# A change to a kernel

A Trainium2 kernel in raw Bass. Each change is traced through the code before it is run; then its result is given, and at the end why.

## The inputs

From the reference program:

~~~python
D_MODEL = 1024
BATCH = 1
SEQ = 512
DEPTH = 2
GRID_W = 64
CTX_LEN = 256
NORM_EPS = 1e-6
ROPE_BASE = 10000.0
N_MOD = 6
MLA_HEADS = 8
MLA_Q_LORA = 384
MLA_KV_LORA = 256
MLA_NOPE = 64
MLA_ROPE = 32
MLA_V = 64
MLA_WIDTH = MLA_HEADS * MLA_V
MLA_SCALE = (MLA_NOPE + MLA_ROPE) ** -0.5
ATTN_Q_BLOCK = 128
POOL_WINDOWS = (2, 4, 8, 16)
POOL_GROUPS = 4
POOL_GROUP_DIM = 128
POOL_WIDTH = POOL_GROUPS * POOL_GROUP_DIM
SWA_Q_HEADS = 8
SWA_KV_HEADS = 2
SWA_HEAD_DIM = 64
SWA_WINDOW = 128
SWA_BLOCK = 128
SWA_WIDTH = SWA_Q_HEADS * SWA_HEAD_DIM
SWA_SCALE = SWA_HEAD_DIM ** -0.5
N_BRANCHES = 3
IN_SPLITS = (MLA_Q_LORA, MLA_KV_LORA, MLA_ROPE, POOL_WIDTH, SWA_Q_HEADS * SWA_HEAD_DIM, SWA_KV_HEADS * SWA_HEAD_DIM, SWA_KV_HEADS * SWA_HEAD_DIM, N_BRANCHES * D_MODEL)
IN_OFFSETS = tuple(sum(IN_SPLITS[:j]) for j in range(len(IN_SPLITS) + 1))
IN_WIDTH = IN_OFFSETS[-1]
N_EXPERTS = 64
TOP_K = 8
N_GROUPS = 8
TOPK_GROUPS = 4
D_EXPERT = 256
D_SHARED = 256
~~~

The reference program's inputs, by name, type and shape:

~~~text
x: float32 [1, 512, 1024]
c: float32 [1, 1024]
ctx: float32 [1, 256, 1024]
c_ctx: float32 [1024]
w_mod: float32 [2, 1024, 6144]
b_mod: float32 [2, 6144]
g_mix: float32 [2, 1024]
g_ffn: float32 [2, 1024]
w_in: float32 [2, 1024, 5024]
g_mla_q: float32 [2, 384]
g_mla_kv: float32 [2, 256]
w_mla_uq: float32 [2, 384, 768]
w_mla_ukv: float32 [2, 256, 1024]
w_pool: float32 [2, 4, 128, 128]
pool_scale: float32 [2, 512]
swa_sink: float32 [2, 8]
w_br_mla: float32 [2, 512, 1024]
w_br_pool: float32 [2, 512, 1024]
w_br_swa: float32 [2, 512, 1024]
w_out: float32 [2, 1024, 1024]
w_router: float32 [2, 1024, 64]
router_bias: float32 [2, 64]
w_exp_gate: float32 [2, 64, 1024, 256]
w_exp_up: float32 [2, 64, 1024, 256]
w_exp_down: float32 [2, 64, 256, 1024]
w_sh_gate: float32 [2, 1024, 256]
w_sh_up: float32 [2, 1024, 256]
w_sh_down: float32 [2, 256, 1024]
g_final: float32 [1024]
~~~

## The kernel

This version passes the check below. Parts that the changes do not touch are left out, as marked.

~~~python
from contextlib import ExitStack
import concourse.bass as bass
from concourse import mybir
F32, F32R, BF16, I32 = mybir.dt.float32, mybir.dt.float32r, mybir.dt.bfloat16, mybir.dt.int32
ALU, ACT, AX = mybir.AluOpType, mybir.ActivationFunctionType, mybir.AxisListType
P = 128
D, DEPTH, SEQ, CTX = 1024, 2, 512, 256
DK = D // P
TOK = CTX + SEQ
NT, CT = TOK // P, CTX // P
EPS = 1e-6
QL, KVL, ROPE, POOLW, SWQ, SWKV = 384, 256, 32, 512, 512, 128
OFF_CQ, OFF_CKV, OFF_U, OFF_QS, OFF_KS, OFF_G = 0, 384, 672, 1184, 1696, 1952
HEADS, NOPE, VD, HD = 8, 64, 64, 64
# ... lines 15 to 30 left out
NVEC = 73
# ... lines 32 to 40 left out
def active(l):
    return list(range(NT)) if l < DEPTH - 1 else list(range(CT, NT))
# ... lines 43 to 46 left out
class Job:
    def __init__(self, kind, args, drain, slot, fill, count):
        self.kind, self.args, self.drain, self.slot, self.fill, self.count = kind, args, drain, slot, fill, count
def make_plan():
    jobs, names, panels = [], {}, []
    counts = {"act": 0, "dve": 0}
    def add(kind, *args, drain=None, panel=None):
        if drain is None:
            jobs.append(Job(kind, args, None, None, None, None))
            return
        counts[drain] += 1
        n = counts["act"] + counts["dve"]
        job = Job(kind, args, drain, (n - 1) % 3, n, counts[drain])
        jobs.append(job)
        names[(kind,) + args] = job
        for p in (panel if isinstance(panel, list) else [panel] if panel else []):
            if not panels or all(q[0] != p for q in panels):
                panels.append([p, job])
            for q in panels:
                if q[0] == p:
                    q[1] = job
    def modulation(l, p, *between):
        add("modr", l, p, drain="act", panel=("mod", l, p))
        for kind, args, kw in between:
# ... lines 71 to 79 left out
    def attention(l, br):
        items = [(t, h) for t in active(l) for h in range(HEADS)]
        late = []
        stacked = [("stack", l)] if br == "s" else None
        add("S", l, br, 0, drain="act" if br == "m" else "dve", panel=stacked)
        for i in range(len(items) + 2):
            if l == 0 and i in {"m": (3, 8, 13, 17), "s": (16,)}[br]:
                more_modulation()
            if i + 1 < len(items):
# ... lines 89 to 99 stand in the diff
    add("cvec", drain="act")
    for l in range(DEPTH):
        add("vec", l, drain="dve")
    for p in range(4):
        modulation(0, p)
    for l in range(DEPTH):
        A = active(l)
# ... lines 107 to 127 left out
        add("ks", l, drain="act", panel=("ks", l))
        add("vs", l, drain="act", panel=("ks", l))
# ... lines 130 to 152 left out
        for which in ("gt1", "A2", "B2"):
# ... lines 154 to 178 left out
def build(nc, x, c, ctx, c_ctx, w_mod, b_mod, g_mix, g_ffn, w_in, g_mla_q, g_mla_kv, w_mla_uq, w_mla_ukv, w_pool,
# ... lines 180 to 188 left out
    with ExitStack() as stack:
        def sb(name, n, dt=F32, rows=P):
            return stack.enter_context(nc.sbuf_tensor(name, [rows, n], dt))
        def sem(name):
            return stack.enter_context(nc.semaphore(name))
# ... lines 194 to 199 left out
        HT = region("region_h", 6144)
        Q = region("region_q", 6144)
        K = region("region_k", 6336)
        VY = region("region_v", 6144)
        C = region("region_c", 4608)
# ... lines 205 to 210 left out
        ident = cst("ident")
# ... lines 212 to 216 left out
        AB = sb("AB", DEPTH * 32)
        ssq, rstd = sb("ssq", 8), sb("rstd", 8)
        zero = sb("zero", 256)
        scores = sb("scores", NT * E)
        key = sb("key", 3 * E)
        over = sb("over", E * (MAXB - 1))
        best = sb("best", 8)
        place = sb("place", NT * 8, I32)
        choices = sb("choices", NT * 8, I32)
        rt = sb("rt", 6 * E)
        rsm = sb("rsm", 64)
        Mb = sb("Mb", NT * E, BF16)
        onesb, trib = sb("onesb", P, BF16), sb("trib", P, BF16)
        nbb, Gb = sb("nbb", 2, BF16), sb("Gb", TABN, BF16)
        endc = sb("endc", 16)
        tab = sb("tab", 2 * TABN + 8, I32, 1)
        idx_in, idx_out = sb("idx_in", 4, I32), sb("idx_out", 2, I32)
# ... lines 234 to 240 stand in the diff
            ("region_x", 6144), ("region_q", 6144), ("region_h", 6144), ("region_v", 6144), ("region_c", 4608),
            ("ring", RING * SLOT)))
        h_hi = XA_r.rearrange("p (k n) -> p k n", k=DK)
        h_lo = HT_r.rearrange("p (k n) -> p k n", k=DK)
        y_hi, y_lo = ({b: v.rearrange("p (c n) -> p c n", c=4) for b, v in parts.items()} for parts in (
# ... lines 246 to 250 left out
        XT = XA[:].rearrange("p (t d) -> p t d", t=NT)
# ... lines 252 to 257 left out
        def modrow(l, p):
            return VY[:, 4096:4608] if (l, p) < (0, 7) else C[:, 4096:4608]
# ... lines 260 to 264 left out
        QT = Q[:].rearrange("p (h n) -> p h n", h=HEADS)
        KT = K[:, 0:6144].rearrange("p (h n) -> p h n", h=HEADS)
        V = VY[:, 0:3072].rearrange("p (t n) -> p t n", t=NT)
        Ym = VY[:, 3072:6144].rearrange("p (c n) -> p c n", c=4)
        cs_m = VY[:, 3072:4096].rearrange("p (a n) -> p a n", a=2)
        cs_s = VY[:, 0:1024].rearrange("p (a n) -> p a n", a=2)
        Ys = VY[:, 0:3072].rearrange("p (c n) -> p c n", c=4)
# ... lines 272 to 279 stand in the diff
        VS = K[:, 5568:6336].rearrange("p (t n) -> p t n", t=NT)
        U = K[:, 0:4 * UW].rearrange("p (c n) -> p c n", c=4)
        UT = K[:, 4 * UW:6 * UW].rearrange("p (c n) -> p c n", c=2)
        MG = K[:, 0:6144].rearrange("p (k n) -> p k n", k=DK)
        SG = C[:, 0:1536].rearrange("p (a n) -> p a n", a=2)
        mtmp = C[:, 1536:3072].rearrange("p (a n) -> p a n", a=2)
# ... lines 286 to 288 left out
        fb = C[:, 0:2048].rearrange("p (a n) -> p a n", a=2)
        junk = C[:, 2048:3072]
        otmp = C[:, 3072:4096]
# ... lines 292 to 304 left out
        PS = stack.enter_context(nc.psum_tensor("ps", [P, 4096], F32))
        slot = [PS[:, 1024 * i:1024 * i + 1024] for i in range(3)]
        OB = [PS[:, 3072:3584], PS[:, 3584:4096]]
# ... lines 308 to 310 left out
        s_con, s_vec, s_mask = sem("s_con"), sem("s_vec"), sem("s_mask")
        s_vecs = [sem(f"s_vecs{l}") for l in range(DEPTH)]
        s_panel = [sem(f"s_panel{i}") for i in range(RING)]
        filled = sem("filled")
        drained = {"act": sem("drained_act"), "dve": sem("drained_dve")}
        s_x, s_xs, s_xr = sem("s_x"), sem("s_xs"), sem("s_xr")
        s_csm, s_css = sem("s_csm"), sem("s_css")
        ssq_ready, var_ready, rstd_ready, xn_ready = sem("ssq_ready"), sem("var_ready"), sem("rstd_ready"), sem("xn_ready")
# ... lines 319 to 325 stand in the diff
        piece_high, piece_low = sem("piece_high"), sem("piece_low")
        q_stacked, k_stacked = [sem("q_high"), sem("q_low")], [sem("k_high"), sem("k_low")]
        u_zero, pooled = sem("u_zero"), sem("pooled")
        x_new, f_ready, s_h = sem("x_new"), sem("f_ready"), [sem("s_h0"), sem("s_h1")]
        w_ready, s_w = sem("w_ready"), [sem("s_w0"), sem("s_w1")]
        sh_silu, sh_ready, s_sh = sem("sh_silu"), sem("sh_ready"), [sem("s_sh0"), sem("s_sh1")]
        setup_dve, s_zero, tab_ready = sem("setup_dve"), sem("s_zero"), sem("tab_ready")
        s_turns = sem("s_turns")
        cT_zero = sem("cT_zero")
        s_row, s_hz, s_acc1, sink_neg = sem("s_row"), sem("s_hz"), sem("s_acc1"), sem("sink_neg")
        s_comb, combined, s_out = [sem(f"s_comb{i}") for i in range(NT)], sem("combined"), sem("s_out")
        s_gfin, fin_ready = sem("s_gfin"), sem("fin_ready")
        loops_done, layer_done = sem("loops_done"), sem("layer_done")
        L = [{n: sem(f"{n}_{l}") for n in ("wgu0", "wgu1", "wgu2", "wgu3", "wdn0", "wdn1", "wdn2", "wdn3",
# ... lines 340 to 343 left out
        s_choice, s_empty, placed = sem("s_choice"), sem("s_empty"), sem("placed")
        chain = {e: [sem(f"chain_{e}"), 0] for e in ("act", "dve", "pool")}
        def step(e, eng, ins):
            chain[e][1] += 1
            ins.then_inc(chain[e][0], 1)
            eng.wait_ge(chain[e][0], chain[e][1])
        def after(eng, *name):
            j = names[name]
            eng.wait_ge(drained[j.drain], j.count)
        def full(l, kind):
            return l < DEPTH - 1 or kind in ("ckv", "kr", "ks")
        def pview(ps, everything, rows=P):
# ... lines 356 to 367 left out
        def key_tiles(l, br, i):
            return [k // P + j for _, k, n in attn(l, br, i)[3] for j in range(n // P)]
        def exp_no(l, i):
            return (HEADS * NT if l else 0) + i + 1
        def tile_no(l, br, t):
            return (2 * NT if l else 0) + (len(active(l)) if br == "s" else 0) + active(l).index(t)
# ... lines 374 to 433 left out
        def _(sp):
# ... lines 435 to 487 left out
            def load_panel(n):
                key, _ = panels[n]
                if n >= RING:
                    sp.wait_ge(filled, panels[n - RING][1].fill)
                for at, ks, src in panel_parts(key):
                    w = src.shape[2]
                    dst = ring[:, SLOT * (n % RING) + at:SLOT * (n % RING) + at + ks * w]
                    sp.dma_start(dst.rearrange("p (k n) -> p k n", k=ks), src).then_inc(s_panel[n % RING], 16)
# ... lines 496 to 507 left out
            for l in range(DEPTH):
# ... lines 509 to 512 left out
                sp.wait_ge(filled, names["yT", l, "m", NT - 1].fill)
                sp.dma_start(cs_s, rope_swa).then_inc(s_css, 16)
                load_until(("wo", l, 1))
                sp.wait_ge(filled, names["b", l, 3, 2, 1].fill)
# ... lines 517 to 526 left out
                sp.wait_ge(filled, names["o", l, A[-1]].fill)
# ... lines 528 to 549 left out
                sp.wait_ge(filled, names["sd", l, A[-1]].fill)
# ... lines 551 to 580 left out
        def _(pe):
            mm = nc.tensor.matmul
# ... lines 583 to 594 left out
            def project3(o, stationary, moving):
                for k, ((wh, wl), (xh, xl)) in enumerate(zip(stationary, moving)):
                    mm(o, wh, xh, start=k == 0, stop=False)
                    mm(o, wh, xl, start=False, stop=False)
                    last = mm(o, wl, xh, start=False, stop=k == len(stationary) - 1)
# ... lines 600 to 602 left out
            def weights2(l, what, col, n):
                i0, per = {"ks": (0, 2), "qs": (4, 1), "u": (12, 1)}[what]
                pe.wait_ge(piece_low, PIECES * l + {"ks": 4, "qs": 12, "u": 20}[what])
                out_ = []
                for k in range(DK):
                    _, at, high = split_piece(l, i0 + k // per)
                    c = 256 * (k % 2) * (per - 1) + col
                    out_.append((high[:, c:c + n], ring_r[:, at + c:at + c + n]))
                return out_
            def turn(ps, tiles):
# ... lines 613 to 619 stand in the diff
                n_blocks = pe.value_load(tab[0:1, 2 * TABN:2 * TABN + 1], min_val=1, max_val=max_blocks(l))
                def turn_tokens(s, gathered):
                    pe.wait_ge(sl[f"gat{s}"], gathered)
                    v = xg[s][:, 0:D].rearrange("s (p k) -> s k p", k=DK)
                    turn(m_tr, [(k * P, v[:, k, :]) for k in range(DK)]).then_inc(sl["tr_done"], 1)
                def gate_up(w, turns, n):
# ... lines 626 to 629 left out
                    for k in range(DK):
                        last = mm(m_gu[s], xgT[:, s, k, :], wgu[w][:, :, k, :], start=k == 0, stop=k == DK - 1)
                    last.then_inc(sl["gu_done"], 1)
                def turn_hidden(s, n):
                    pe.wait_ge(sl["h_ready"], n + 1)
                    hv = hb[:, s, :].rearrange("s (p c) -> s c p", c=2)
                    turn(m_h, [(cc * P, hv[:, cc, :]) for cc in range(2)]).then_inc(sl["hT_done"], 1)
# ... lines 637 to 662 left out
            for job in jobs:
                kind, a = job.kind, job.args
                if job.drain:
                    ps = slot[job.slot]
                    if len(fills) >= 3:
                        pe.wait_ge(drained[fills[-3].drain], fills[-3].count)
# ... lines 669 to 737 left out
                elif kind == "S":
# ... lines 739 to 753 left out
                    for at, key, n in parts:
                        if br == "m":
                            last = mm(ps[:, at:at + n], QT[0:96, h, t * P:t * P + P], KT[0:96, h, key:key + n], start=True, stop=True)
                            continue
                        for low in range(2):
                            last = mm(ps[:, at:at + n], QQ[:, h, t * P:t * P + P], keys2(l)[:, low, h // 4, key:key + n],
                                      start=low == 0, stop=low == 1)
                elif kind == "T":
                    l, br, i = a
                    if br == "m":
                        after(pe, "S", l, br, i)
                    else:
                        pe.wait_ge(exp_ready, exp_no(l, i))
                    n = len(key_tiles(l, br, i))
                    last = turn(ps, [(j * P, Pb[:, i % 2, j * P:j * P + P]) for j in range(n)])
# ... lines 769 to 791 stand in the diff
                    src = QS[a[1] % 2] if kind == "qsp" else KS
                    last = mm(ps[:, 0:SEQ], cst("perm16"), src[:, CTX:TOK], start=True, stop=True)
                elif kind == "vs":
                    w = weights2(a[0], "ks", SWKV, SWKV)
                    for t in range(NT):
# ... lines 797 to 810 left out
                elif kind in ("g", "b"):
                    l, n2, b, cc = a
                    buf = panel(("merge", l, n2, b))
                    if kind == "g":
# ... lines 815 to 818 left out
                        for k0, piece in gate_weights(i):
                            for k in range(piece.shape[1] // 256):
                                lo = at + 256 * (k0 + k)
                                w.append((piece[:, 256 * k + cc * P:256 * k + cc * P + P], ring_r[:, lo:lo + P]))
                        for col, tok, n in [(0, 0, TOK // 2), (512, TOK // 2, TOK // 2)] if full(l, kind) else [(0, CTX, SEQ)]:
                            last = project3(ps[:, col:col + n], w, rows2(tok, n))
# ... lines 825 to 831 stand in the diff
                        pe.wait_ge(y_low, 8 * l + 4 * b)
                        pe.wait_ge(w_low, GATE_PANELS * l + gate_panel(l, n2, b) + 1)
                        at = SLOT * (panel_no["merge", l, n2, b] % RING) + cc * P
                        w = [(ring_r[:, at + 3072 + 256 * k:at + 3072 + 256 * k + P],
                              ring_r[:, at + 2048 + 256 * k:at + 2048 + 256 * k + P]) for k in range(4)]
# ... lines 837 to 839 left out
                elif kind == "bc":
                    l, which, s = a
                    pe.wait_ge(setup_dve, 2 * l + 2)
                    for k in range(DK):
                        last = mm(ps[:, k * P:k * P + P], column(l, which, s, k).broadcast_to([P, P]), ident,
# ... lines 845 to 902 left out
                elif kind == "moe":
                    for before in fills[-3:]:
                        pe.wait_ge(drained[before.drain], before.count)
                    moe(a[0])
                    loop_end(pe)
                if job.drain:
                    last.then_inc(filled, 1)
        @block.scalar
        def _(act):
            A_ = nc.scalar.activation
            def copy(o, i):
                return A_(o, i, ACT.Copy)
            def copy_scaled(o, i, factor):
                return A_(o, i, ACT.Copy, scale=factor)
            def moe(l):
# ... lines 918 to 920 left out
                def tokens(s, count):
                    act.wait_ge(sl["tr_done"], count)
                    copy(xgT[:, s, 0:4, :], m_tr[:, 0:512].rearrange("p (k s) -> p k s", k=4)).then_inc(sl["xgT_a"], 1)
                def silu(s, count):
                    act.wait_ge(sl["gu_done"], count)
# ... lines 926 to 930 left out
                with act.Fori(0, max_turns(l) // UNROLL) as m:
                    with act.If(UNROLL * m < n_blocks):
                        for r in range(UNROLL):
                            n, s = UNROLL * m + r + 1, (r + 1) % 2
                            with act.If(n < n_blocks):
                                silu(s, n + 1)
                            with act.If(n + 1 < n_blocks):
                                tokens(1 - s, n + 2)
                            with act.If(n <= n_blocks):
# ... lines 940 to 945 stand in the diff
                    act.wait_ge(filled, names["yT", l, "s", NT - 1].fill)
                for k0, piece in gate_weights(i):
                    ins = copy(piece, ring[:, at + 256 * k0:at + 256 * k0 + piece.shape[1]])
                if gate_key(l, i)[3]:
                    ins = copy(ring_r[:, at + 3072:at + 4096], ring[:, at + 2048:at + 3072])
                ins.then_inc(w_high, 1)
            for job in jobs:
                kind, a, ps = job.kind, job.args, slot[job.slot] if job.drain else None
# ... lines 954 to 959 stand in the diff
                        ins = A_(HT[:, t * D:t * D + D], XT[:, t, :], ACT.Square, accum_out=ssq[:, t:t + 1])
                    ins.then_inc(ssq_ready, 1)
                    act.wait_ge(var_ready, norm_no(l, 0))
                    A_(rstd[:, 0:NT], ssq[:, 0:NT], ACT.Sqrt).then_inc(rstd_ready, 1)
                if kind == "pm" and a[1] == 0:
                    weights_high(l, 0)
                if mine:
                    act.wait_ge(filled, job.fill)
# ... lines 968 to 970 left out
                elif kind == "modr":
                    last = copy(modrow(*a), ps[:, 0:512])
                elif kind == "h" and mine:
# ... lines 974 to 994 left out
                elif kind == "krp":
                    act.wait_ge(roped, roped_no(l, "k"))
                    for h in range(HEADS):
                        ins = copy(KT[64:96, h, :], kr)
                    ins.then_inc(rope_copied, 1)
# ... lines 1000 to 1002 left out
                elif kind == "qrp":
                    j = a[1]
                    act.wait_ge(roped, roped_no(l, j))
                    for h in range(4 * j, 4 * j + 4):
                        ins = copy(sview(QT[64:96, h, :], full(l, kind)),
                                   sview(qr[32 * (h % 4):32 * (h % 4) + 32, j, :], full(l, kind)))
                    ins.then_inc(rope_copied, 1)
# ... lines 1010 to 1016 left out
                elif kind == "S":
# ... lines 1018 to 1020 left out
                    g = tile_no(l, br, t)
                    if br == "m":
                        act.wait_ge(max_ready, max_no(l, i))
                    else:
                        after(act, "S", l, br, i)
                    if br == "m":
                        last = A_(Pb[:, i % 2, 0:w], ps[:, 0:w], ACT.Exp, scale=-1.0, bias=nb[:, 8 * (g % 2) + h:8 * (g % 2) + h + 1],
                                  accum_out=den[:, 8 * (g % 2) + h:8 * (g % 2) + h + 1])
                    else:
                        A_(Pb[:, i % 2, 0:w], Pb[:, i % 2, 0:w], ACT.Exp, scale=-1.0, bias=nb[:, 8 * (g % 2) + h:8 * (g % 2) + h + 1],
                           accum_out=den[:, 8 * (g % 2) + h:8 * (g % 2) + h + 1]).then_inc(exp_ready, 1)
                        if h == HEADS - 1:
# ... lines 1033 to 1044 stand in the diff
                    last = A_(sview(QS[a[1] % 2], full(l, kind)), pview(ps, full(l, kind)), ACT.Copy, scale=-SWA_SCALE)
                elif kind == "ks":
                    last = copy(sview(KS, True), pview(ps, True))
                elif kind == "qsp":
                    act.wait_ge(roped, 8 * l + 5 + a[1])
                    for h in (2 * a[1], 2 * a[1] + 1):
                        r, _ = halves(h)
                        copy(sview(QQ[r:r + 64, h, :], full(l, "qs")), sview(QS[a[1] % 2][r:r + 64, :], full(l, "qs")))\
                            .then_inc(q_stacked[0], 1)
                    if a[1] == 3:
                        act.wait_ge(filled, panels[panel_no["stack", l] - RING][1].fill)
                        for kv in range(2):
                            for r in (64 * kv, 64 - 64 * kv):
                                copy(keys2(l)[r:r + 64, 0, kv, :], KS[64 * kv:64 * kv + 64, :]).then_inc(k_stacked[0], 1)
                elif kind == "vs":
                    last = copy(VS, ps[:, 0:TOK].rearrange("p (t n) -> p t n", t=NT))
                elif kind == "u":
                    if a[1] == 0:
                        act.wait_ge(u_zero, l + 1)
                    last = copy(U[:, a[1], UL:UL + SEQ], ps[:, 0:SEQ])
                    if l < DEPTH - 1:
                        last = copy(U[:, a[1], UC:UC + CTX], ps[:, 512:512 + CTX])
                elif kind == "g":
                    i = gate_no(*a[1:])
                    if i >= 2:
                        after(act, "b", l, *gate_args(i - 2))
                    ev = full(l, kind)
# ... lines 1072 to 1077 stand in the diff
                    if a[3] == 0 and i + 1 < GATE_PANELS:
                        weights_high(l, i + 1)
                elif kind == "bc":
                    if a[1] == "gt2":
                        after(act, "o", l, active(l)[-1])
                    last = copy(BC[a[1], a[2]], ps)
                elif kind == "o":
                    n = active(l).index(a[1])
                    after(act, "o", l, a[1])
# ... lines 1087 to 1089 left out
                elif kind == "f":
                    last = copy(hT[:, :, a[1] * P:a[1] * P + P], ps.rearrange("p (k n) -> p k n", k=DK))
                elif kind == "r":
                    last = A_(scores[:, a[1] * E:a[1] * E + E], ps[:, 0:E], ACT.Sigmoid)
                elif kind == "sg":
                    n = active(l).index(a[1])
                    act.wait_ge(filled, job.fill)
# ... lines 1097 to 1128 left out
                if last is not None:
                    last.then_inc(drained["act"], 1)
                if kind == "S" and a[1] == "m" and a[2] in HALF:
                    k = HALF.index(a[2])
                    copy(h_hi[:, k, :], hT[:, k, :]).then_inc(h_high, 1)
                for i in split_now(kind, a) if kind != "qsp" else ():
                    key, at, high = split_piece(l, i)
                    loaded(act, key)
                    if i == 4:
                        act.wait_ge(filled, panels[panel_no["qs_high", l] - RING][1].fill)
                    elif i == 12:
                        act.wait_ge(filled, names["yT", l, "m", NT - 1].fill)
                    copy(high, ring[:, at:at + 512]).then_inc(piece_high, 1)
        @block.vector
        def _(dve):
            vec = nc.vector
            tt, ts, stt = vec.tensor_tensor, vec.tensor_scalar, vec.scalar_tensor_tensor
            def link(ins):
                step("dve", dve, ins)
            def rotate(rows, ps, tables, br, n_rows=P):
                lat, tmp = rows[:, CTX:TOK], tmp_rope[br][0:n_rows, 0:SEQ]
                tt(tmp, ps[0:n_rows, 0:SEQ], tables[0:n_rows, 1, :], ALU.mult)
                ins = tt(lat, lat, tables[0:n_rows, 0, :], ALU.mult)
                link(ins)
                return tt(lat, lat, tmp, ALU.add)
            def weights_low(l, i):
                at = SLOT * (panel_no[gate_key(l, i)] % RING)
                dve.wait_ge(w_high, GATE_PANELS * l + i + 1)
                for k0, piece in gate_weights(i):
                    a, b = at + 256 * k0, at + 256 * k0 + piece.shape[1]
                    ins = tt(ring_r[:, a:b], ring[:, a:b], piece, ALU.subtract)
                if gate_key(l, i)[3]:
                    a, b, c = at + 2048, at + 3072, at + 4096
                    ins = tt(ring_r[:, a:b], ring[:, a:b], ring_r[:, b:c], ALU.subtract)
                ins.then_inc(w_low, 1)
# ... lines 1164 to 1166 left out
            def route(l, t):
# ... lines 1168 to 1175 left out
                for g in range(GROUPS):
                    ins = vec.max(g8[:, g, :], sel[:, 8 * g:8 * g + 8])
# ... lines 1178 to 1201 left out
                ts(Wt[:, n % 2, :], t3, inv, ROUTED, ALU.mult, ALU.mult).then_inc(w_ready, 1)
            def place_tokens(l, t, ps):
# ... lines 1204 to 1210 left out
                vec.tensor_reduce(b, past, AX.X, ALU.add).then_inc(drained["dve"], 1)
                dve.wait_ge(drained["dve"], names["pos", l, t].count)
# ... lines 1213 to 1216 left out
            def moe(l):
                sl = L[l]
                n_blocks = dve.value_load(tab[0:1, 2 * TABN:2 * TABN + 1], min_val=1, max_val=max_blocks(l))
                def tokens(s, count):
                    dve.wait_ge(sl["tr_done"], count)
                    vec.tensor_copy(xgT[:, s, 4:8, :], m_tr[:, 512:1024].rearrange("p (k s) -> p k s", k=4))\
                        .then_inc(sl["xgT_b"], 1)
                def hidden(s, w, n):
                    e = dve.value_load(tab[0:1, bass.ds(n, 1)], min_val=0, max_val=E - 1)
                    dve.wait_ge(sl["silu_done"], n + 1)
                    stt(hb[:, s, :], s1[:, s, :], xg[w][:, bass.ds(e + D, 1)], m_gu[s][:, DE:2 * DE],
                        ALU.mult, ALU.mult).then_inc(sl["h_ready"], 1)
                def turned_hidden(s, n):
                    dve.wait_ge(sl["hT_done"], n + 1)
                    vec.tensor_copy(hTb[:, s, :], m_h).then_inc(sl["hT_ev"], 1)
# ... lines 1232 to 1238 left out
                with dve.Fori(0, max_turns(l) // UNROLL) as m:
                    with dve.If(UNROLL * m < n_blocks):
                        for r in range(UNROLL):
# ... lines 1242 to 1246 left out
                            with dve.If(n <= n_blocks):
                                dve.wait_ge(sl["dn_done"], n)
                                dve.wait_ge(sl[f"scat{1 - s}"], 16 * (UNROLL // 2 * m + r // 2 + 1))
                                vec.tensor_copy(yb[:, 1 - s, 512:1024], m_y[:, 512:1024]).then_inc(sl["y_b"], 1)
                            with dve.If(n < n_blocks):
                                turned_hidden(s, n)
            def combine(l):
# ... lines 1254 to 1266 left out
                for i, t in enumerate(A):
# ... lines 1268 to 1270 left out
                    tt(XT[:, t, :], XT[:, t, :], a[:, 0, :], ALU.add).then_inc(combined, 1)
# ... lines 1272 to 1274 left out
            vec.memset(cT[:], 0.0).then_inc(cT_zero, 1)
# ... lines 1276 to 1278 left out
            vec.memset(zero[:], 0.0).then_inc(s_zero, 1)
            for job in jobs:
                kind, a, ps = job.kind, job.args, slot[job.slot] if job.drain else None
                mine = job.drain == "dve"
                l = a[0] if a else 0
                last = None
                if kind == "mod" and a == (0, 0):
# ... lines 1286 to 1288 left out
                    for t in range(NT):
                        ts(XN[:, t, :], XT[:, t, :], rstd[:, t:t + 1], None, ALU.mult).then_inc(xn_ready, 1)
# ... lines 1291 to 1298 left out
                if mine:
                    dve.wait_ge(filled, job.fill)
# ... lines 1301 to 1306 left out
                elif kind == "mod":
# ... lines 1308 to 1313 left out
                    if a[1] in (3, 11):
                        last.then_inc(drained["dve"], 1)
                        last = None
                        dve.wait_ge(drained["dve"], job.count)
                        i, g, m = (0, V_GM, 1) if a[1] == 3 else (1, V_GF, 4)
                        gain = vecT[:, l * NVEC + g:l * NVEC + g + DK].unsqueeze(2).broadcast_to([P, DK, 2])
                        ins = stt(AB[:, l * 32 + 16 * i:l * 32 + 16 * i + 16].rearrange("p (k s) -> p k s", s=2),
                                  modT[:, l * 96 + 16 * m:l * 96 + 16 * m + 16].rearrange("p (k s) -> p k s", s=2),
                                  1.0, gain, ALU.add, ALU.mult)
                        ins.then_inc(setup_dve, 1)
# ... lines 1324 to 1330 left out
                elif kind in ("rq", "rk"):
# ... lines 1332 to 1334 left out
                    ts(v, pview(ps, ev), 1.0 / (KVL if i else QL), EPS, ALU.mult, ALU.add).then_inc(drained["dve"], 1)
                    dve.wait_ge(drained["dve"], job.count)
                    vec.reciprocal(v, v).then_inc(rms_rec, 1)
                    dve.wait_ge(rms_sqrt, 2 * l + 2 - i)
                    n, buf, g0 = (2, ckvT, V_GKV) if i else (3, cqT, V_GQ)
                    for k in range(n):
                        y = sview(buf[:, k, :], ev)
                        ins = stt(y, y, vecT[:, l * NVEC + g0 + k:l * NVEC + g0 + k + 1], v, ALU.mult, ALU.mult)
                    ins.then_inc(cn_ready, 1)
# ... lines 1344 to 1350 left out
                elif kind in ("qsp", "ksp"):
# ... lines 1352 to 1355 left out
                    if kind == "qsp":
                        dve.sem_inc(drained["dve"], 1)
# ... lines 1358 to 1376 left out
                elif kind == "S":
# ... lines 1378 to 1381 left out
                    dve.wait_ge(filled, job.fill)
                    b1 = nb[:, 8 * (g % 2) + h:8 * (g % 2) + h + 1]
                    if br == "m":
                        vec.tensor_reduce(b1, ps[:, 0:w], AX.X, ALU.min).then_inc(max_ready, 1)
                    else:
# ... lines 1387 to 1392 left out
                        ns = sink[:, (2 * l + 1) * HEADS + h:(2 * l + 1) * HEADS + h + 1]
                        vec.tensor_tensor_reduce(Pb[:, i % 2, 0:w], ps[:, at:at + w], band, 1.0, ns, ALU.add, ALU.min,
                                                 b1).then_inc(drained["dve"], 1)
                        if h == HEADS - 1:
                            dve.wait_ge(drained["dve"], job.count)
                            tt(nb[:, 16 + 8 * (g % 2):24 + 8 * (g % 2)], nb[:, 8 * (g % 2):8 * (g % 2) + 8],
# ... lines 1399 to 1406 stand in the diff
                    dve.wait_ge(o_full, g + 1)
                    d8, r8 = den[:, 8 * (g % 2):8 * (g % 2) + 8], rden[:, 8 * (g % 2):8 * (g % 2) + 8]
                    if br == "s":
# ... lines 1410 to 1417 stand in the diff
                    last = ts(Yp[:, g, CTX:TOK], ps[:, 0:SEQ], sc, None, ALU.mult)
                    if l < DEPTH - 1:
                        last = ts(Yp[:, g, 0:CTX], ps[:, 512:512 + CTX], sc, None, ALU.mult)
                elif kind == "b":
                    _, n2, b, cc = a
                    i = gate_no(n2, b, cc)
                    after(dve, "g", *a)
                    ev = full(l, kind)
                    gate, mrow = sview(SG[:, i % 2, :], ev), sview(MG[:, 2 * n2 + cc, :], ev)
                    if b == 0:
                        last = tt(mrow, gate, pview(ps, ev), ALU.mult)
# ... lines 1429 to 1433 left out
                    if cc == 0 and i + 1 < GATE_PANELS:
                        last.then_inc(drained["dve"], 1)
                        last = None
                        weights_low(l, i + 1)
                elif kind == "o":
# ... lines 1439 to 1448 left out
                    tt(XT[:, t, :], XT[:, t, :], otmp, ALU.add).then_inc(drained["dve"], 1)
# ... lines 1450 to 1457 left out
                    tt(fr, fr, BC["B2", s], ALU.add).then_inc(f_ready, 1)
# ... lines 1459 to 1478 left out
                elif kind == "tab":
# ... lines 1480 to 1485 left out
                    last.then_inc(drained["dve"], 1)
                    last = None
                    dve.wait_ge(drained["dve"], job.count)
# ... lines 1489 to 1493 left out
                if last is not None:
                    last.then_inc(drained["dve"], 1)
                elif kind in ("krp", "qrp", "ksp"):
                    dve.sem_inc(drained["dve"], 1)
                if kind == "T" and a[1] == "m" and a[2] in HALF:
                    k = HALF.index(a[2])
                    dve.wait_ge(h_high, DK * l + k + 1)
                    tt(h_lo[:, k, :], hT[:, k, :], h_hi[:, k, :], ALU.subtract).then_inc(h_low, 1)
                for i in split_now("S" if kind == "T" else kind, a) if kind in ("T", "qsp") else ():
                    _, at, high = split_piece(l, i)
                    dve.wait_ge(piece_high, PIECES * l + i + 1)
                    tt(ring_r[:, at:at + 512], ring[:, at:at + 512], high, ALU.subtract).then_inc(piece_low, 1)
        @block.gpsimd
        def _(pool):
# ... lines 1508 to 1511 left out
            for l in range(DEPTH):
                pool.dma_start(bias[:, l * E:l * E + E], router_bias[l].partition_broadcast(P)).then_inc(s_row, 16)
                pool.dma_start(sink[:, 2 * l * HEADS:(2 * l + 1) * HEADS], swa_sink[l].partition_broadcast(P)).then_inc(s_row, 16)
            pool.wait_ge(s_con, 16)
            pool.wait_ge(s_row, 32 * DEPTH)
            for l in range(DEPTH):
                ins = gp.tensor_scalar(sink[:, (2 * l + 1) * HEADS:(2 * l + 2) * HEADS],
                                       sink[:, 2 * l * HEADS:(2 * l + 1) * HEADS], -1.0, None, ALU.mult)
            ins.then_inc(sink_neg, 1)
# ... lines 1521 to 1526 left out
            for l in range(DEPTH):
                A, sl = active(l), L[l]
                pool.wait_ge(filled, names["yT", l, "m", NT - 1].fill)
# ... lines 1530 to 1532 left out
                for g in range(4):
# ... lines 1534 to 1545 left out
                    for start, n in ((UL, SEQ), (UC, CTX))[:2 if l < DEPTH - 1 else 1]:
                        for side in range(2):
                            v = w[:, start + side * (n - 8):start + side * (n - 8) + 8]
                            ins = gp.tensor_tensor(v, v, edge[:, side, :], ALU.mult)
                        link(ins)
                    for start, n in ((UL, SEQ), (UC, CTX))[:2 if l < DEPTH - 1 else 1]:
                        ins = gp.tensor_tensor(u[:, start:start + n], w[:, start:start + n], u[:, start:start + n], ALU.subtract)
                    ins.then_inc(pooled, 1)
# ... lines 1554 to 1597 left out
                pool.wait_ge(filled, names["sd", l, A[-1]].fill)
# ... lines 1599 to 1668 left out
def kernel(**inputs):
# ... lines 1670 to 1674 left out
    for name, a in [(n, inputs[n]) for n in _INS] + list(constants().items()):
        a = np.ascontiguousarray(a)
        arrays[f"in_{name}"] = a
        args.append(nc.dram_tensor(f"in_{name}", a.shape, mybir.dt.from_np(a.dtype), kind="ExternalInput").ap())
    args.append(nc.dram_tensor("out_0", (1, SEQ, D), F32, kind="ExternalOutput").ap())
# ... lines 1680 to 1682 left out
~~~

## The check

Each version is built for the chip and then run in the instruction-level simulator with its race detector on. The run must end, and the outputs must be finite and agree with the reference within bounds. A version can fail by a data race, a semaphore race, a deadlock, NaN or inf, wrong values, a read of memory that it has not written, or a refusal by the build. The simulator fills memory that was never written with NaN and refuses most reads of bytes that still belong to an earlier tile.

## Change 1, to the kernel above

~~~diff
--- before.py
+++ after.py
@@ -89,11 +89,14 @@
                 add("S", l, br, i + 1, drain="act" if br == "m" else "dve", panel=stacked)
             if i < len(items):
                 add("T", l, br, i, drain="act" if i % 2 else "dve")
+            if br == "m" and i % 2 and i + 1 < len(items):
+                after, first = names["S", l, br, i + 1], names["T", l, br, i]
+                after.count, first.count = first.count, after.count
             for t in late:
                 add("yT", l, br, t, drain="act")
             late = []
-            if 1 <= i <= len(items):
-                add("PV", l, br, i - 1)
+            if i >= 2 and i % 2 == 0:
+                add("PV", l, br, i - 2)
                 if items[i - 1][1] == HEADS - 1:
                     late.append(items[i - 1][0])
     alt = ["act", "dve"]
@@ -234,7 +237,7 @@
         bias = sb("bias", DEPTH * E)
         sink = sb("sink", 2 * DEPTH * HEADS)
         mx, nb = sb("mx", 4), sb("nb", 32)
-        den, rden = sb("den", 16), sb("rden", 16)
+        den, rden, rden_wide2 = sb("den", 16), sb("rden", 16), sb("rden_wide", 256)
         def split_view(name, n):
             return nc.alloc_sbuf_tensor_at(f"{name}_split", [P, n], F32R, offset=start[name])[:]
         XA_r, Q_r, HT_r, VY_r, C_r, ring_r = (split_view(*v) for v in (
@@ -272,8 +275,8 @@
         Yp = Q[:, 0:3072].rearrange("p (c n) -> p c n", c=4)
         Y = {"m": Ym, "s": Ys}
         Pb = C[:, 0:1536].rearrange("p (a n) -> p a n", a=2)
-        PTb = C[:, 1536:3072].rearrange("p (a n) -> p a n", a=2)
-        ytok = C[:, 3072:4096].rearrange("p (a n) -> p a n", a=2)
+        PTb = C[:, 1536:3840].rearrange("p (a n) -> p a n", a=3)
+        rden_wide = [C[:, 3840:4096], rden_wide2[:]]
         QS = [C[:, 2560 + 768 * i:3328 + 768 * i] for i in range(2)]
         QQ = Q_r.rearrange("p (h n) -> p h n", h=HEADS)
         KS = K[:, 4800:5568]
@@ -319,7 +322,8 @@
         pre_ssq, pre_var, pre_rstd, summed = sem("pre_ssq"), sem("pre_var"), sem("pre_rstd"), sem("summed")
         rms_rec, rms_sqrt, cn_ready = sem("rms_rec"), sem("rms_sqrt"), sem("cn_ready")
         roped, rope_copied = sem("roped"), sem("rope_copied")
-        max_ready, exp_ready, o_full, o_drained = sem("max_ready"), sem("exp_ready"), sem("o_full"), sem("o_drained")
+        max_ready, exp_ready, o_full, rden_ready = sem("max_ready"), sem("exp_ready"), sem("o_full"), sem("rden_ready")
+        y_ready = sem("y_ready")
         sink_sum, sink_exp = sem("sink_sum"), sem("sink_exp")
         h_high, h_low, w_high, w_low = sem("h_high"), sem("h_low"), sem("w_high"), sem("w_low")
         y_high, y_low = sem("y_high"), sem("y_low")
@@ -613,7 +617,7 @@
                 for at, t in tiles:
                     last = nc.tensor.transpose(ps[0:t.shape[1], at:at + t.shape[0]], t, ident[0:t.shape[0], 0:t.shape[0]])
                 return last
-            tiles_done = [0]
+            tiles_done = []
             def moe(l):
                 sl = L[l]
                 pe.wait_ge(tab_ready, l + 1)
@@ -769,23 +773,26 @@
                 elif kind == "PV":
                     l, br, i = a
                     t, h = attn(l, br, i)[:2]
-                    g = tiles_done[0]
+                    g = len(tiles_done)
                     after(pe, "T", l, br, i)
+                    after(pe, "T", l, br, i + 1)
                     if h == 0 and g >= 2:
-                        pe.wait_ge(o_drained, g - 1)
+                        pe.wait_ge(y_ready, g - 1)
                     ks = key_tiles(l, br, i)
                     for j, kt in enumerate(ks):
-                        v = V[:, kt, VD * h:VD * h + VD] if br == "m" else VS[:, kt, HD * (h // 4):HD * (h // 4) + HD]
-                        last = mm(OB[g % 2][:, VD * h:VD * h + VD], PTb[:, i % 2, j * P:j * P + P], v,
-                                  start=j == 0, stop=j == len(ks) - 1)
-                    if h == HEADS - 1:
+                        for hh in range(2):
+                            v = V[:, kt, VD * (h + hh):VD * (h + hh) + VD] if br == "m" else VS[:, kt, HD * (h // 4):HD * (h // 4) + HD]
+                            last = mm(OB[g % 2][VD * hh:VD * hh + VD, VD * h:VD * h + P], v, PTb[:, (i + hh) % 3, j * P:j * P + P],
+                                      start=j == 0, stop=j == len(ks) - 1)
+                    if h == HEADS - 2:
                         last.then_inc(o_full, 1)
-                        tiles_done[0] += 1
+                        tiles_done.append((l, br, t))
                 elif kind == "yT":
                     l, br, t = a
                     g = tile_no(l, br, t)
-                    pe.wait_ge(o_drained, g + 1)
-                    last = turn(ps, [(j * P, ytok[:, g % 2, j * P:j * P + P]) for j in range(4)])
+                    pe.wait_ge(rden_ready, g + 1)
+                    for j in range(4):
+                        last = nc.tensor.transpose(ps[:, j * P:j * P + P], rden_wide[j // 2][:, j % 2 * P:j % 2 * P + P], ident)
                 elif kind in ("qsp", "ksp"):
                     l = a[0]
                     after(pe, kind[:2], *a)
@@ -825,7 +832,7 @@
                     elif b == 0:
                         w = chunks(buf[:, 2048:3072], 4, 256)
                         if n2 == cc == 0:
-                            after(pe, "yT", l, "m", NT - 1)
+                            pe.wait_ge(y_ready, tile_no(l, "m", NT - 1) + 1)
                         last = project(ps, [w[:, k, cc * P:cc * P + P] for k in range(4)], [Ym[:, k, :] for k in range(4)],
                                        full(l, kind))
                     else:
@@ -940,6 +947,11 @@
                                 act.wait_ge(sl["dn_done"], n)
                                 act.wait_ge(sl[f"scat{1 - s}"], 16 * (UNROLL // 2 * m + r // 2 + 1))
                                 copy(yb[:, 1 - s, 0:512], m_y[:, 0:512]).then_inc(sl["y_a"], 1)
+            def turned(l, br, i):
+                job = names["T", l, br, i]
+                n = P * len(key_tiles(l, br, i))
+                act.wait_ge(filled, job.fill)
+                copy(PTb[:, i % 3, 0:n], slot[job.slot][:, 0:n]).then_inc(drained["act"], 1)
             def weights_high(l, i):
                 at = loaded(act, gate_key(l, i))
                 if i == 0:
@@ -954,6 +966,10 @@
                 mine = job.drain == "act"
                 l = a[0] if a else 0
                 last = None
+                if kind == "T":
+                    continue
+                if kind == "S" and a[2] and names["T", l, a[1], a[2] - 1].drain == "act":
+                    turned(l, a[1], a[2] - 1)
                 if kind == "modr" and a == (0, 0):
                     for t in range(NT):
                         act.wait_ge(s_x, 32)
@@ -1033,12 +1049,11 @@
                             act.wait_ge(sink_sum, sink_no(l, t))
                             A_(nb[:, 16 + 8 * (g % 2):24 + 8 * (g % 2)], nb[:, 16 + 8 * (g % 2):24 + 8 * (g % 2)], ACT.Exp)\
                                 .then_inc(sink_exp, 1)
-                elif kind == "T" and mine:
-                    n = P * len(key_tiles(l, a[1], a[2]))
-                    last = copy(PTb[:, a[2] % 2, 0:n], ps[:, 0:n])
                 elif kind == "yT":
                     t = a[2]
                     last = copy(Y[a[1]][:, :, t * P:t * P + P], ps[:, 0:512].rearrange("p (c n) -> p c n", c=4))
+                elif kind == "PV" and a[2] + 2 == HEADS * len(active(l)):
+                    turned(l, a[1], a[2] + 1)
                 elif kind == "qs":
                     if a[1] >= 2:
                         act.wait_ge(q_stacked[1], 8 * l + 2 * a[1] - 2)
@@ -1072,6 +1087,8 @@
                     A_(sview(SG[:, i % 2, :], ev), pview(ps, ev), ACT.Sigmoid).then_inc(drained["act"], 1)
                     if a[1] == a[3] == 0 and a[2]:
                         t0 = 0 if full(l, kind) else CTX
+                        if a[2] == 2:
+                            act.wait_ge(y_ready, tile_no(l, "s", NT - 1) + 1)
                         for k in range(4):
                             copy(y_hi[a[2]][:, k, t0:TOK], (Ym, Yp, Ys)[a[2]][:, k, t0:TOK]).then_inc(y_high, 1)
                     i = gate_panel(*a[:3])
@@ -1399,8 +1416,8 @@
                                sink[:, 2 * l * HEADS:(2 * l + 1) * HEADS], ALU.add).then_inc(sink_sum, 1)
                 elif kind == "T" and mine:
                     n = P * len(key_tiles(l, a[1], a[2]))
-                    last = vec.tensor_copy(PTb[:, a[2] % 2, 0:n], ps[:, 0:n])
-                elif kind == "PV" and a[2] % HEADS == HEADS - 1:
+                    last = vec.tensor_copy(PTb[:, a[2] % 3, 0:n], ps[:, 0:n])
+                elif kind == "PV" and a[2] % HEADS == HEADS - 2:
                     _, br, i = a
                     t = attn(l, br, i)[0]
                     g = tile_no(l, br, t)
@@ -1410,8 +1427,15 @@
                         dve.wait_ge(sink_exp, sink_no(l, t))
                         link(tt(d8, d8, nb[:, 16 + 8 * (g % 2):24 + 8 * (g % 2)], ALU.add))
                     link(vec.reciprocal(r8, d8))
-                    tt(ytok[:, g % 2, :].rearrange("p (h n) -> p h n", h=HEADS), OB[g % 2].rearrange("p (h n) -> p h n", h=HEADS),
-                       r8.unsqueeze(2).broadcast_to([P, HEADS, VD]), ALU.mult).then_inc(o_drained, 1)
+                    for i in range(2):
+                        ins = vec.tensor_copy(rden_wide[i].rearrange("p (h n) -> p h n", h=4),
+                                              r8[:, 4 * i:4 * i + 4].unsqueeze(2).broadcast_to([P, 4, VD]))
+                    ins.then_inc(rden_ready, 1)
+                elif kind == "yT":
+                    t = a[2]
+                    y = Y[a[1]][:, :, t * P:t * P + P]
+                    after(dve, *(("yT",) + a))
+                    tt(y, y, OB[tile_no(*a) % 2].rearrange("p (c n) -> p c n", c=4), ALU.mult).then_inc(y_ready, 1)
                 elif kind == "pm":
                     g = a[1]
                     sc = vecT[:, l * NVEC + V_PS + g:l * NVEC + V_PS + g + 1]
~~~

### Trace

1. Hunks in order.
 - Plan: swaps `count` of S(i+1) and T(i) for odd i in branch m; PV is added at even i >= 2 as PV(i-2).
 - `rden_wide` 256 columns added.
 - C region: PTb becomes three buffers 1536:3840, `rden_wide[0]` is C 3840:4096, `ytok` is gone.
 - `o_drained` is replaced by `rden_ready` and `y_ready`.
 - PE: PV does a pair of heads into partition halves of OB; yT transposes `rden_wide`; the `b` job with b=0 waits on `y_ready`.
 - Act: `turned` drains odd T jobs at the next S, or at the last PV; g with b=2 waits on `y_ready`.
 - DVE: PTb %3, the PV step at head 6, and a yT multiply reading OB.

2. Do the swapped counts match what act increments? Branch m, i=1: `add("S",2)` takes count c, T(1) takes c+1; swapped, T(1)=c and S(2)=c+1. Act skips T, and at S(2) runs `turned(l, a[1], a[2] - 1)` first, then Exp with `last.then_inc`. The order is T then S, as counted. A yT added at i=9 follows with c+2 on both sides. At i=3 `more_modulation()` comes before S(4), so no act job stands between S(i+1) and T(i). The last item, i=47, has no S(48), and its count is unswapped. Act drains it at PV(46), where `a[2] + 2 == 48`. Between T(47) and PV(46) the plan adds nothing: i=47 is odd, and the yT of items[47] comes at i=49. Counts agree.

3. Branch s: S drains on dve, T(odd) on act. No swap is needed, since S adds nothing to `drained["act"]`. Act at S(10) runs turned(9), then yT later. This matches the plan order T(9), yT. For layer 1 there are 32 items and the last PV is 30; 30+2=32 holds.

4. Can act waiting for T(i) before draining S(i+1) stop PE? PE fills S(i+1), then T(i), which needs `fills[-3]`. For T(1) the fills are S0, S1, T0, S2, so it waits on S1, already drained at act's previous S. With modulation, T(3) sees modr, mod, S4 before it, so the wait is on modr. S(i+1) is always fills[-1]. T(i) also waits for S(i), earlier on act. No cycle.

5. Does PV(i-2) at even i wait for something later? `after(pe, "T", l, br, i + 1)` there means T(i-1), odd, drained by act at S(i), which is queued at i-1. At the end, PE reaches PV(46) and act reaches turned(47) at that same job; T(47) was filled earlier. The range `len(items) + 2` reaches i=48 for PV(46) and i=49 for the last yT.

6. PTb reuse. T(i) writes buffer i%3, last used by T(i-3). For i=4, T(1) is read by PV(0), issued at plan i=2 before T(4). For i=5, T(2) is read by PV(2) at i=4, before T(5) at i=5. For i=47, T(44) is read by PV(44) at i=46. The copier waits for the fill of T(i), and the Trainium skill (TensorE page) says MATMULs start and complete in program order, so the old reads are over. Extent: 1536+3*768=3840, which meets `rden_wide[0]` exactly, and modrow starts at 4096.

7. C against QS (2560:4096). QS[1] now overlaps `rden_wide[0]`. After branch m, the last reader is PE's yT; act drains that yT before it writes any QS. In branch s the first writers, T1 at 2304:3072 and T2 at 3072:3840, come after S scores that are built on QQ, itself copied from QS. The PE wait lines for `q_stacked` in S are left out, but the old T1 write already rested on the same range start. The placement of u's `high` pieces is also left out, and cannot be judged.

8. Output shape and banks. `v` is [128,64] stationary, PTb is [128,128] moving, giving 64 by 128 at partitions 64*hh, columns 64*h for even h: 0, 128, 256, 384. Partition start 64 is a legal column tile. Could the start flags of the interleaved groups clear each other? hh=0 writes quadrants 0 and 1, hh=1 quadrants 2 and 3; per the PSUM page of the Trainium skill, a first matmul clears bank times written quadrants, so the groups are independent. The next head pair starts after the previous pair closed, and loses only bits. Both matmuls use all rows, so no different row tiles share the bank. In branch s h and h+1 share `h // 4` as h is even.

9. Values. Row 64*hh+d of chunk h/2 is the feature order of Y. `rden_wide[i]` holds heads 4i..4i+3, 64 columns each; transpose j takes heads 2j and 2j+1. Act copies it to Y, and dve multiplies by OB in [p,c,n] order. One PSUM input and one SBUF input: legal for VectorE. The product is the normalised output in the transposed layout.

10. Handshakes. dve at PV(6) waits `o_full` g+1; it implies PV finished, hence T(7), hence Exp 7 and all eight `den`. `link(vec.reciprocal(r8, d8))` orders the read of r8. The increment of `rden_ready` sits on the second copy, and dve is strict FIFO. PE yT waits g+1. Overwrite of the single `rden_wide` by tile g+1: dve has passed `after(dve, *(("yT",) + a))` for tile g, so PE's transposes are finished.
 That wait is new on dve: at i=9 dve has done S(10)'s reduce, so act can do turned(9), S(10), yT. In branch s, act needs dve's S(10), also done. No deadlock.

11. OB reuse: PV of g=2 waits `y_ready` 1, raised by tile 0's multiply; g-1 for each later g. While dve reads OB[0], PE writes OB[1] or a slot: different banks. `len(tiles_done)` advances at h==6, once per tile, and g matches `tile_no`.

12. Readers of Y after the in-place multiply. Branch m: the b job waits `tile_no(l,"m",NT-1)+1`, which is 6 for layer 0. Branch s: act waits before copying `y_hi[2]`; dve's low part follows `y_high`. Yp is written elsewhere. cs_s goes to VY 0:1024, apart from Ym. modrow in VY 4096:4608 overlaps Ym from tile 2 on, drained at i=25, after p=6: the order is unchanged.

13. Names: `after` is rebound only inside `attention` of `make_plan`. In dve, `for i in range(2)` overwrites i after its last use. `rden_wide2` is initialised by the copy before the transposes. Growth is 1 KiB and one semaphore; neither total can be formed here.

14. No fault stands. The riskiest new access is the in-place `tt(y, y, OB[...])`, closed by `after(dve, *(("yT",) + a))` before it and `y_ready` after it. Left-over risk lies in unseen regions and limits. The forecast is a pass.

Verdict before the run: it passes the check (chance of passing: 82 in 100).

### Result

The version passed the check. It also gave the right result on a Trainium2 chip.

## Why change 1 passed

A near version failed with a data race:

~~~text
RaceCondition: Single-core race (core 0)
READ(region_c) without proper synchronization with prior op WRITE(region_c) which is Activation instruction #69, but this READ is only synchronized with Activation instructions through #68.
Prior Instruction I-9936 : ACT Activation wait:S[max_ready]>=3 out=[dt.float32@region_c_set:[[4608, 128], [1, 256]], dt.float32@den_set+2:[[16, 128], [1, 1]]] in=[dt.float32@ps_set+1024:[[4096, 128], [1, 256]], dt.float32@nb_set+2:[[32, 128], [1, 1]], -1, 0] func=ActivationFunctionType.Exp  update:S[drained_act]++1
[cut]
~~~

From that version to this one:

~~~diff
--- before.py
+++ after.py
@@ -90,4 +90,7 @@
             if i < len(items):
                 add("T", l, br, i, drain="act" if i % 2 else "dve")
+            if br == "m" and i % 2 and i + 1 < len(items):
+                after, first = names["S", l, br, i + 1], names["T", l, br, i]
+                after.count, first.count = first.count, after.count
             for t in late:
                 add("yT", l, br, t, drain="act")
~~~

The place that the near version breaks is the act order in branch "m". The plan adds `S` i + 1 before odd `T` i, but act skips `T` jobs and calls `turned(l, a[1], a[2] - 1)` before that `S` job's Exp. The copy therefore raises `drained["act"]` first. `after.count, first.count = first.count, after.count` gives the lower count to `T` and the higher to `S`, matching act.

The near version lacks only this swap. Its Exp waits `S[max_ready]>=3` and writes `den_set+2` and 256 columns at the start of `region_c`: that is `S` item 2 of layer 0, into `Pb` slot 0. The reader is cut from the message; it is likely PE's transpose for `T` item 2, after `after(pe, "S", l, br, i)`. With the old count, the copy of `T` item 1 already meets that wait, so PE is ordered only through instruction #68, while the Exp is #69.

The rule comes from the code and the message: a counted wait covers only as many increments as it names, in the order in which the engine raises them. PE's wait for the copy itself, `after(pe, "T", l, br, i + 1)`, would then have carried the higher count and stayed safe. What the near version does on a chip is not run.

The trace in hindsight. The forecast was right. Step 2 decided it: it gave T(1)=c and S(2)=c+1 after the swap and set them against act's order, copy then Exp. It did not say which PE read the swap protects; the near run fills that in.

Step 14 ranked the in-place multiply as riskiest; the near run shows that the counts break without the swap, and no run shown tests the multiply's waits alone.

Step 4's "T(3) sees modr, mod, S4" and step 12's "after p=6" rested on left-out lines, those of `modulation` and `more_modulation` among them. Step 7 left the `q_stacked` wait and the placement of the `high` pieces open, and step 13 left the space and semaphore totals open. The pass settles what steps 7 and 13 left open for the build and the simulator, and the chip run gave the right result.

To carry over. When a change makes an engine handle two jobs in another order than the plan that numbered them, list that engine's increments in their new order. Check that each job's stored count is the position of its own increment, and name the reader that relies on it.
